# Temporaries of the last token pair and the hidden-activation tiles of the Winograd MLP: which tag they draw slots from and when they are allocated

A Trainium2 kernel in Tile, reviewed for correctness before it was run.

## The reference

~~~python
import math
import jax, jax.numpy as jnp
from jax import lax
import numpy as np
D_MODEL = 1024
BATCH = 1
SEQ = 1024
DEPTH = 2
HEAD_DIM = 64
MIX_W = D_MODEL
MIX_HALF = MIX_W // 2
FOX_HEADS = MIX_HALF // HEAD_DIM
FOX_W = FOX_HEADS * HEAD_DIM
SSD_HD = HEAD_DIM
SSD_HEADS = MIX_HALF // SSD_HD
SSD_W = SSD_HEADS * SSD_HD
SSD_GROUPS = 2
SSD_STATE = 64
SSD_CONV = 4
SSD_CONV_DIM = SSD_W + 2 * SSD_GROUPS * SSD_STATE
SSD_CHUNK = 128
SB_HEADS = MIX_HALF // HEAD_DIM
SB_W = SB_HEADS * HEAD_DIM
GLA_HEADS = 4
GLA_DV = MIX_HALF // GLA_HEADS
GLA_DK = GLA_DV // 2
GLA_RANK = 16
GLA_CHUNK = 16
GLA_GATE_NORM = 16.0
D_FF = 4 * D_MODEL
Q_BLOCK = 128
EPS = 1e-5
N_EVEN = (DEPTH + 1) // 2
N_ODD = DEPTH // 2
AB_SPLITS = (FOX_W, FOX_W, FOX_W, FOX_HEADS, SSD_W, SSD_CONV_DIM, SSD_HEADS)
AB_IN = sum(AB_SPLITS)
CD_SPLITS = (SB_W, SB_W, SB_W, GLA_HEADS * GLA_DK, GLA_HEADS * GLA_DK,
             GLA_HEADS * GLA_DV, GLA_RANK, GLA_HEADS * GLA_DV)
CD_IN = sum(CD_SPLITS)
kernel_name = 'hybrid_fox_ssd_stickbreak_gla_trunk'
def _split(h, sizes):
    idx = [int(i) for i in np.cumsum(sizes)[:-1]]
    return jnp.split(h, idx, axis=-1)
def rms_norm(x, w):
    xf = x.astype(jnp.float32)
    y = xf * lax.rsqrt(jnp.mean(xf * xf, axis=-1, keepdims=True) + EPS)
    return (y * w.astype(jnp.float32)).astype(x.dtype)
def _to_heads(t, n_heads):
    b, l, _ = t.shape
    return t.reshape(b, l, n_heads, -1).transpose(0, 2, 1, 3)
def _from_heads(t):
    b, h, l, d = t.shape
    return t.transpose(0, 2, 1, 3).reshape(b, l, h * d)
def _gather_blocks(out):
    nb, b, h, q, d = out.shape
    return out.transpose(1, 2, 0, 3, 4).reshape(b, h, nb * q, d)
def forgetting_attention(q, k, v, log_f):
    L = q.shape[2]
    scale = HEAD_DIM ** -0.5
    F = jnp.cumsum(log_f, axis=-1)
    key_pos = jnp.arange(L)
    def block(i):
        start = i * Q_BLOCK
        qb = lax.dynamic_slice_in_dim(q, start, Q_BLOCK, axis=2)
        Fb = lax.dynamic_slice_in_dim(F, start, Q_BLOCK, axis=2)
        s = jnp.einsum('bhqd,bhkd->bhqk', qb, k).astype(jnp.float32) * scale
        s = s + Fb[..., :, None] - F[..., None, :]
        qpos = start + jnp.arange(Q_BLOCK)
        mask = qpos[:, None] >= key_pos[None, :]
        p = jax.nn.softmax(jnp.where(mask, s, -jnp.inf), axis=-1)
        return jnp.einsum('bhqk,bhkd->bhqd', p.astype(v.dtype), v)
    return _gather_blocks(lax.map(block, jnp.arange(L // Q_BLOCK)))
def stick_breaking_attention(q, k, v):
    L = q.shape[2]
    scale = HEAD_DIM ** -0.5
    key_pos = jnp.arange(L)
    def block(i):
        start = i * Q_BLOCK
        qb = lax.dynamic_slice_in_dim(q, start, Q_BLOCK, axis=2)
        z = jnp.einsum('bhqd,bhkd->bhqk', qb, k).astype(jnp.float32) * scale
        qpos = start + jnp.arange(Q_BLOCK)
        mask = key_pos[None, :] < qpos[:, None]
        log_beta = jax.nn.log_sigmoid(z)
        log_rest = jnp.where(mask, jax.nn.log_sigmoid(-z), 0.0)
        suffix = lax.cumsum(log_rest, axis=3, reverse=True) - log_rest
        a = jnp.where(mask, jnp.exp(log_beta + suffix), 0.0)
        return jnp.einsum('bhqk,bhkd->bhqd', a.astype(v.dtype), v)
    return _gather_blocks(lax.map(block, jnp.arange(L // Q_BLOCK)))
def causal_depthwise_conv(x, w, b):
    c = x.shape[-1]
    y = lax.conv_general_dilated(
        x, w[:, None, :].astype(x.dtype), window_strides=(1,),
        padding=[(w.shape[0] - 1, 0)], dimension_numbers=('NWC', 'WIO', 'NWC'),
        feature_group_count=c)
    return y + b.astype(x.dtype)
def _chunk_recurrence(decay, local):
    def step(s, inp):
        d, loc = inp
        return s * d + loc, s
    init = jnp.zeros_like(local[:, 0])
    _, prev = lax.scan(step, init, (jnp.moveaxis(decay, 1, 0), jnp.moveaxis(local, 1, 0)))
    return jnp.moveaxis(prev, 0, 1)
def ssd_chunked(x, dt, A, Bm, Cm, d_skip):
    b, L, H, P = x.shape
    rep = H // SSD_GROUPS
    Q = SSD_CHUNK
    nc = L // Q
    Bh = jnp.repeat(Bm, rep, axis=2).reshape(b, nc, Q, H, SSD_STATE)
    Ch = jnp.repeat(Cm, rep, axis=2).reshape(b, nc, Q, H, SSD_STATE)
    xc = x.reshape(b, nc, Q, H, P)
    dtc = dt.reshape(b, nc, Q, H)
    xdt = xc * dtc[..., None]
    a_cum = jnp.cumsum(dtc * A, axis=2)
    causal = (jnp.arange(Q)[:, None] >= jnp.arange(Q)[None, :])[:, :, None]
    seg = a_cum[:, :, :, None, :] - a_cum[:, :, None, :, :]
    lmat = jnp.exp(jnp.where(causal, seg, -jnp.inf))
    scores = jnp.einsum('bclhn,bcshn->bclsh', Ch, Bh) * lmat
    y_diag = jnp.einsum('bclsh,bcshp->bclhp', scores, xdt)
    decay_to_end = jnp.exp(a_cum[:, :, -1:, :] - a_cum)
    local = jnp.einsum('bcshn,bcsh,bcshp->bchpn', Bh, decay_to_end, xdt)
    chunk_decay = jnp.exp(a_cum[:, :, -1, :])[..., None, None]
    prev = _chunk_recurrence(chunk_decay, local)
    y_off = jnp.einsum('bclhn,bchpn,bclh->bclhp', Ch, prev, jnp.exp(a_cum))
    y = y_diag + y_off + d_skip[None, None, None, :, None] * xc
    return y.reshape(b, L, H, P)
def gla_chunked(q, k, v, log_a):
    b, L, H, K = q.shape
    V = v.shape[-1]
    Q = GLA_CHUNK
    nc = L // Q
    qc = q.reshape(b, nc, Q, H, K)
    kc = k.reshape(b, nc, Q, H, K)
    vc = v.reshape(b, nc, Q, H, V)
    g = jnp.cumsum(log_a.reshape(b, nc, Q, H, K), axis=2)
    causal = (jnp.arange(Q)[:, None] >= jnp.arange(Q)[None, :])[:, :, None, None]
    rel = g[:, :, :, None] - g[:, :, None, :]
    decay = jnp.exp(jnp.where(causal, rel, -jnp.inf))
    attn = jnp.einsum('bcthk,bcshk,bctshk->bctsh', qc, kc, decay)
    o_intra = jnp.einsum('bctsh,bcshv->bcthv', attn, vc)
    g_last = g[:, :, -1]
    k_dec = kc * jnp.exp(g_last[:, :, None] - g)
    local = jnp.einsum('bcshk,bcshv->bchkv', k_dec, vc)
    prev = _chunk_recurrence(jnp.exp(g_last)[..., None], local)
    o_inter = jnp.einsum('bcthk,bchkv->bcthv', qc * jnp.exp(g), prev)
    return (o_intra + o_inter).reshape(b, L, H, V)
def mixer_fox_ssd(h, w_in, f_bias, conv_w, conv_b, dt_bias, a_log, d_skip, ssd_norm_w, w_out):
    b, L, _ = h.shape
    proj = h @ w_in
    fq, fk, fv, f_logit, z, xbc, dt_raw = _split(proj, AB_SPLITS)
    log_f = jax.nn.log_sigmoid((f_logit + f_bias).astype(jnp.float32)).transpose(0, 2, 1)
    y_fox = forgetting_attention(_to_heads(fq, FOX_HEADS), _to_heads(fk, FOX_HEADS),
                                 _to_heads(fv, FOX_HEADS), log_f)
    y_fox = _from_heads(y_fox)
    xbc = jax.nn.silu(causal_depthwise_conv(xbc, conv_w, conv_b))
    xs, bm, cm = _split(xbc, (SSD_W, SSD_GROUPS * SSD_STATE, SSD_GROUPS * SSD_STATE))
    dt = jax.nn.softplus((dt_raw + dt_bias).astype(jnp.float32))
    A = -jnp.exp(a_log.astype(jnp.float32))
    y = ssd_chunked(xs.reshape(b, L, SSD_HEADS, SSD_HD), dt, A,
                    bm.reshape(b, L, SSD_GROUPS, SSD_STATE),
                    cm.reshape(b, L, SSD_GROUPS, SSD_STATE), d_skip.astype(jnp.float32))
    y = y.reshape(b, L, SSD_W) * jax.nn.silu(z.astype(jnp.float32))
    y = rms_norm(y.reshape(b, L, SSD_GROUPS, SSD_W // SSD_GROUPS),
                 ssd_norm_w.reshape(SSD_GROUPS, SSD_W // SSD_GROUPS)).reshape(b, L, SSD_W)
    cat = jnp.concatenate([y_fox.astype(h.dtype), y.astype(h.dtype)], axis=-1)
    return cat @ w_out
def mixer_sb_gla(h, w_in, gate_w2, gate_b, gla_norm_w, w_out):
    b, L, _ = h.shape
    proj = h @ w_in
    sq, sk, sv, gq, gk, gv, g_low, gr = _split(proj, CD_SPLITS)
    y_sb = _from_heads(stick_breaking_attention(_to_heads(sq, SB_HEADS), _to_heads(sk, SB_HEADS),
                                                _to_heads(sv, SB_HEADS)))
    gate_logits = (g_low @ gate_w2 + gate_b).astype(jnp.float32).reshape(b, L, GLA_HEADS, GLA_DK)
    log_a = jax.nn.log_sigmoid(gate_logits) / GLA_GATE_NORM
    o = gla_chunked(gq.reshape(b, L, GLA_HEADS, GLA_DK) * (GLA_DK ** -0.5),
                    gk.reshape(b, L, GLA_HEADS, GLA_DK),
                    gv.reshape(b, L, GLA_HEADS, GLA_DV), log_a)
    o = rms_norm(o, gla_norm_w).reshape(b, L, GLA_HEADS * GLA_DV) * jax.nn.silu(gr)
    cat = jnp.concatenate([y_sb.astype(h.dtype), o.astype(h.dtype)], axis=-1)
    return cat @ w_out
def squared_relu_mlp(h, w_up, w_down):
    u = jax.nn.relu(h @ w_up)
    return (u * u) @ w_down
def setup_inputs(seed: int = 0) -> dict:
    key = jax.random.key(seed)
    ks = jax.random.split(key, 20)
    f32 = jnp.float32
    def nrm(k, shape, fan):
        return jax.random.normal(k, shape, f32) * (fan ** -0.5)
    def gain(k, shape):
        return 1.0 + 0.02 * jax.random.normal(k, shape, f32)
    x = jax.random.normal(ks[0], (BATCH, SEQ, D_MODEL), f32)
    norm_mix = gain(ks[1], (DEPTH, D_MODEL))
    norm_mlp = gain(ks[2], (DEPTH, D_MODEL))
    norm_final = gain(ks[3], (D_MODEL,))
    w_in_ab = nrm(ks[4], (N_EVEN, D_MODEL, AB_IN), D_MODEL)
    fox_f_bias = jax.random.uniform(ks[5], (N_EVEN, FOX_HEADS), f32, 1.0, 4.0)
    ssd_conv_w = nrm(ks[6], (N_EVEN, SSD_CONV, SSD_CONV_DIM), SSD_CONV)
    ssd_conv_b = 0.02 * jax.random.normal(ks[7], (N_EVEN, SSD_CONV_DIM), f32)
    dt0 = jnp.exp(jax.random.uniform(ks[8], (N_EVEN, SSD_HEADS), f32,
                                     math.log(1e-3), math.log(1e-1)))
    ssd_dt_bias = dt0 + jnp.log(-jnp.expm1(-dt0))
    ssd_a_log = jnp.log(jax.random.uniform(ks[9], (N_EVEN, SSD_HEADS), f32, 1.0, 16.0))
    ssd_d = gain(ks[10], (N_EVEN, SSD_HEADS))
    ssd_norm = gain(ks[11], (N_EVEN, SSD_W))
    w_out_ab = nrm(ks[12], (N_EVEN, MIX_W, D_MODEL), MIX_W)
    w_in_cd = nrm(ks[13], (N_ODD, D_MODEL, CD_IN), D_MODEL)
    gla_gate_w2 = nrm(ks[14], (N_ODD, GLA_RANK, GLA_HEADS * GLA_DK), GLA_RANK)
    gla_gate_b = 0.02 * jax.random.normal(ks[15], (N_ODD, GLA_HEADS * GLA_DK), f32)
    gla_norm = gain(ks[16], (N_ODD, GLA_DV))
    w_out_cd = nrm(ks[17], (N_ODD, MIX_W, D_MODEL), MIX_W)
    w_mlp_up = nrm(ks[18], (DEPTH, D_MODEL, D_FF), D_MODEL)
    w_mlp_down = nrm(ks[19], (DEPTH, D_FF, D_MODEL), D_FF)
    return {'x': x, 'norm_mix': norm_mix, 'norm_mlp': norm_mlp, 'norm_final': norm_final,
            'w_in_ab': w_in_ab, 'fox_f_bias': fox_f_bias, 'ssd_conv_w': ssd_conv_w,
            'ssd_conv_b': ssd_conv_b, 'ssd_dt_bias': ssd_dt_bias, 'ssd_a_log': ssd_a_log,
            'ssd_d': ssd_d, 'ssd_norm': ssd_norm, 'w_out_ab': w_out_ab,
            'w_in_cd': w_in_cd, 'gla_gate_w2': gla_gate_w2, 'gla_gate_b': gla_gate_b,
            'gla_norm': gla_norm, 'w_out_cd': w_out_cd,
            'w_mlp_up': w_mlp_up, 'w_mlp_down': w_mlp_down}
def reference(x, norm_mix, norm_mlp, norm_final, w_in_ab, fox_f_bias, ssd_conv_w, ssd_conv_b,
              ssd_dt_bias, ssd_a_log, ssd_d, ssd_norm, w_out_ab, w_in_cd, gla_gate_w2,
              gla_gate_b, gla_norm, w_out_cd, w_mlp_up, w_mlp_down):
    h = x
    for i in range(DEPTH):
        j = i // 2
        u = rms_norm(h, norm_mix[i])
        if i % 2 == 0:
            mix = mixer_fox_ssd(u, w_in_ab[j], fox_f_bias[j], ssd_conv_w[j], ssd_conv_b[j],
                                ssd_dt_bias[j], ssd_a_log[j], ssd_d[j], ssd_norm[j], w_out_ab[j])
        else:
            mix = mixer_sb_gla(u, w_in_cd[j], gla_gate_w2[j], gla_gate_b[j], gla_norm[j],
                               w_out_cd[j])
        h = h + mix.astype(h.dtype)
        u = rms_norm(h, norm_mlp[i])
        h = h + squared_relu_mlp(u, w_mlp_up[i], w_mlp_down[i]).astype(h.dtype)
    return rms_norm(h, norm_final)
_first_inputs = setup_inputs
def setup_inputs(seed=0):
    import zlib
    import numpy as np
    out = dict(_first_inputs(seed))
    spreads = {}
    factors = {'norm_final': 3.004,
     'ssd_conv_b': 3.228,
     'ssd_d': 7.773,
     'ssd_norm': 3.981,
     'gla_gate_b': 8.0,
     'gla_norm': 8.0}
    for name, (base, spread) in spreads.items():
        noise = np.random.default_rng([zlib.crc32(name.encode()), seed]).standard_normal(out[name].shape)
        drawn = base * np.exp(spread * noise) if base else spread * noise
        out[name] = __import__('jax').numpy.asarray(drawn.astype(out[name].dtype))
    for name, factor in factors.items():
        out[name] = (out[name] * factor).astype(out[name].dtype)
    return out
_narrow_inputs = setup_inputs
def setup_inputs(seed=0):
    out = dict(_narrow_inputs(seed))
    wider = {'norm_mlp': 4.04, 'norm_final': 3.37, 'ssd_d': 3.47, 'gla_norm': 4.33}
    for name, times in wider.items():
        mean = out[name].mean()
        out[name] = (mean + times * (out[name] - mean)).astype(out[name].dtype)
    return out
_drawn_inputs = setup_inputs
def setup_inputs(seed=0):
    import zlib
    import numpy as np
    out = dict(_drawn_inputs(seed))
    spreads = {}
    factors = {}
    for name, (base, spread) in spreads.items():
        noise = np.random.default_rng([zlib.crc32(name.encode()), seed]).standard_normal(out[name].shape)
        drawn = base * np.exp(spread * noise) if base else spread * noise
        out[name] = __import__('jax').numpy.asarray(drawn.astype(out[name].dtype))
    for name, factor in factors.items():
        out[name] = (out[name] * factor).astype(out[name].dtype)
    return out
~~~

## The kernel before

This version deadlocked:

~~~text
DeadlockException: Deadlock detected!
Tile E_2440_11214 (needed by I-11215, InstDMACopy from kernel.py::263) is waiting for a slot of tag 'E' of pool 'f0' (bufs=1); all of that tag's slots are held by E_1283_5084.
Tile f_1430_6238 (needed by I-6299, InstTensorTensor from kernel.py::297) is waiting for a slot of tag 'f' of pool 'f0' (bufs=5); all of that tag's slots are held by f_1428_6235, f_1429_6237, f_1438_6252, f_1440_6267, f_1449_6291.
Tile raw_1474_6432 (needed by I-6433, InstDMACopy from kernel.py::75) is waiting for a slot of tag 'raw' of pool 'wp' (bufs=5); all of that tag's slots are held by raw_1432_6240, raw_1442_6282, raw_1443_6284, raw_1468_6420, raw_1471_6426.
If the tiles on a line above must be live at the same time, raise bufs= for their tag or give some of them another tag.
  line 935, in kernel: with tile.TileContext(nc) as tc:
~~~

Parts that the change does not touch are left out, as marked.

~~~python
from contextlib import ExitStack
import concourse.bass as bass
import concourse.tile as tile
from concourse import mybir
from concourse.masks import make_identity
from concourse._compat import with_exitstack
F32 = mybir.dt.float32
F32R = mybir.dt.float32r
I32 = mybir.dt.int32
AF = mybir.ActivationFunctionType
ALU = mybir.AluOpType
PSUM = bass.MemoryType.PSUM
DRAM = bass.MemoryType.DRAM
P = 128
T = 1024
D = 1024
NTB = T // P
NKC = D // P
HF = 512
EPS = 1e-5
BIG = 1.0e30
WH = 528
NWH = 6
NRAW = 5
NORM_ACT = (4, 6)
NB = {"mm": 3, "sc": 2, "tr": 2, "av": 1}
class Net:
    def __init__(self, tc, ctx):
# ... lines 29 to 32 left out
        open_ = lambda **k: ctx.enter_context(tc.tile_pool(**k))
# ... lines 34 to 45 left out
    def t(self, pool, shape, tag, dt=F32, bufs=None):
        self.n += 1
        k = {} if bufs is None else {"bufs": bufs}
        return pool.tile(list(shape), dt, tag=tag, name=f"{tag}_{self.n}", **k)
    def mm(self):
        self.turn += 1
        x = "msmsa"[self.turn % 5] if self.free else "m"
        if x == "s":
            return self.sc()
# ... lines 55 to 76 left out
    def wsplit(self, src, n, pool=None):
# ... lines 78 to 80 left out
        elif pool == "raw":
            hi, lo = (self.t(self.wp, [P, WH], "raw", F32R, bufs=NRAW)[:, :n] for _ in range(2))
        else:
            hi = self.t(pool, [P, n], "wxh", F32R, bufs=2)
            lo = self.t(pool, [P, n], "wxl", F32R, bufs=2)
        self.split(hi, lo, src)
        return hi, lo
    def parts(self, srcs, a, b, per, pool=None):
        out = []
        for i in range(0, a, per):
            r = self.raw([(c0, c1, s[:, i:i + per]) for c0, c1, s in srcs], per, b)
            x = self.wsplit(r, per * b, pool if i >= a - 2 * per else None)
            x = [y.rearrange("p (a b) -> p a b", a=per) for y in x]
            out += [(x[0][:, k], x[1][:, k]) for k in range(per)]
        return out
    def rstd(self, pool, ssq, n, w):
        nc = self.nc
        ms = self.t(pool, [P, w], "ms", bufs=2)
        nc.vector.tensor_scalar(ms, ssq, 1.0 / n, EPS, ALU.mult, ALU.add)
        rs = self.t(pool, [P, w], "rs", bufs=2)
        nc.gpsimd.tensor_tensor(rs, ms, self.mhalf[:, :w], op=ALU.pow)
        return rs
    def normed(self, pool, src, w, out):
        nc = self.nc
        ssq = self.t(pool, [P, 1], "ssq", bufs=2)
        nc.scalar.activation(out, src, AF.Square, accum_out=ssq)
        rs = self.rstd(pool, ssq, D, 1)
        nc.vector.scalar_tensor_tensor(out, src, rs, w, ALU.mult, ALU.mult)
    def norm_T(self, pool, src, w, tb, xn=None):
        nc = self.nc
        xn = self.t(pool, [P, D], "xn", bufs=2) if xn is None else xn
        self.normed(pool, src, w, xn)
        hf, o = tb // 4, (tb % 4) * P
        for g in range(2):
            ps = self.tr()
            for k in range(4):
                kc = 4 * g + k
                nc.tensor.transpose(ps[:, k * P:(k + 1) * P], xn[:, kc * P:(kc + 1) * P], self.ident)
            v = ps.rearrange("p (k t) -> p k t", k=4)
            self.split(self.uh[hf][:, 4 * g:4 * g + 4, o:o + P],
                       self.ul[hf][:, 4 * g:4 * g + 4, o:o + P], v)
    def projA(self, w, c0, evict):
        v = w[:, c0:c0 + P].rearrange("(k p) c -> p k c", p=P)
        ws = self.parts([(0, P, v)], NKC, P, 4)
        nc = self.nc
        for hf in range(2):
            ps = self.mm()
            for kc in range(NKC):
                wh, wl = ws[kc]
                for i, (a, b) in enumerate(((wh, self.uh), (wh, self.ul), (wl, self.uh))):
                    nc.tensor.matmul(ps, a, b[hf][:, kc], start=kc == 0 and i == 0,
                                     stop=kc == NKC - 1 and i == 2)
            evict(hf, ps)
    def group(self, srcs, n):
        return self.parts(srcs, NKC, n, 2)
    def mulB(self, ws, tb, n):
        nc = self.nc
        hf, o = tb // 4, (tb % 4) * P
        ps = self.mm()[:, :n]
        for kc in range(NKC):
            wh, wl = ws[kc]
            uh, ul = self.uh[hf][:, kc, o:o + P], self.ul[hf][:, kc, o:o + P]
            for i, (a, b) in enumerate(((uh, wh), (uh, wl), (ul, wh))):
                nc.tensor.matmul(ps, a, b, start=kc == 0 and i == 0,
                                 stop=kc == NKC - 1 and i == 2)
        return ps
    def whole(self, w, c0, pool):
        v = w[:, c0:c0 + HF].rearrange("(k p) c -> p k c", p=P)
        return self.parts([(0, HF, v)], NKC, HF, 1, pool)
    def qk_pair(self, w, cq, ck):
        nc = self.nc
        qs = [self.t(self.qp, [P, T], f"qs{e}", F32R) for e in range(2)]
        kh = [self.t(self.qp, [P, T], f"kh{e}", F32R) for e in range(2)]
        kl = self.t(self.qp, [P, T], "kl", F32R)
        def put_q(hf, ps):
            hs = slice(hf * HF, (hf + 1) * HF)
            for e in range(2):
                own, oth = slice(64 * e, 64 * e + 64), slice(64 - 64 * e, 128 - 64 * e)
                nc.scalar.mul(qs[e][own, hs], ps[own], 0.125)
                nc.vector.scalar_tensor_tensor(qs[e][oth, hs], ps[own], 0.125,
                                               qs[e][own, hs].bitcast(F32), ALU.mult, ALU.subtract)
        def put_k(hf, ps):
            hs = slice(hf * HF, (hf + 1) * HF)
            for e in range(2):
                own, oth = slice(64 * e, 64 * e + 64), slice(64 - 64 * e, 128 - 64 * e)
                nc.scalar.copy(kh[e][own, hs], ps[own])
                nc.scalar.copy(kh[e][oth, hs], ps[own])
                nc.vector.tensor_tensor(out=kl[own, hs], in0=ps[own],
                                        in1=kh[e][own, hs].bitcast(F32), op=ALU.subtract)
        self.projA(w, cq, put_q)
        self.projA(w, ck, put_k)
        return qs, kh, kl
    def v_tiles(self):
        return [self.t(self.qp, [P, T], "v", F32R, bufs=8).rearrange("p (h d) -> p h d", d=P)
                for _ in range(NTB)]
    def put_v(self, v, tb, h0, n, ps):
        x = ps.rearrange("p (h d) -> p h d", d=64)
        y = v[tb][:, h0:h0 + n]
        self.split(y[:, :, 0:64], y[:, :, 64:128], x)
    def attend(self, pool, p, qkt, v, rows, catT):
        nc = self.nc
        qs, kh, kl = qkt
        for e in range(2):
            h, own = 2 * p + e, slice(64 * e, 64 * e + 64)
            for hf in range(2):
                av = self.av()
                nj = 4 * hf + 4
                probs = []
                for i in range(4 * hf, nj):
                    n = (i + 1) * P
                    ts = slice(i * P, (i + 1) * P)
                    chunks = []
                    for c in range(0, n, HF):
                        m = min(HF, n - c)
                        ps = self.sc()
                        nc.tensor.matmul(ps[:, :m], qs[e][:, ts], kh[e][:, c:c + m],
                                         start=True, stop=False)
                        nc.tensor.matmul(ps[:, :m], qs[e][own, ts], kl[own, c:c + m],
                                         start=False, stop=True)
                        chunks.append((c, m, ps))
                    probs.append(rows(h, i, n, chunks))
                lag = []
                def apply(j, o, halves):
                    for k, x in enumerate(halves):
                        nc.tensor.matmul(av[:, o:], v[j][:, h], x[:, o:],
                                         start=j == 0 and k == 0, stop=j == nj - 1 and k == 1)
                for j in range(nj):
                    o = max(j - 4 * hf, 0) * P
                    ps = self.tr()
                    for i in range(max(j, 4 * hf), nj):
                        k = i - 4 * hf
                        nc.tensor.transpose(ps[:, k * P:(k + 1) * P],
                                            probs[k][:, j * P:(j + 1) * P], self.ident)
                    ph = self.t(pool, [P, HF], "ph", F32R, bufs=3)
                    pl = self.t(pool, [P, HF], "pl", F32R, bufs=3)
                    self.split(ph[:, o:], pl[:, o:], ps[:, o:])
                    lag.append((j, o, (ph, pl)))
                    if len(lag) > 2:
                        apply(*lag.pop(0))
                for x in lag:
                    apply(*x)
                lo = self.t(pool, [64, HF], "ylo", bufs=1)
                nc.scalar.copy(lo, av[64:128])
                y = self.t(pool, [64, HF], "y", bufs=1)
                nc.vector.tensor_tensor(out=y, in0=av[0:64], in1=lo, op=ALU.add)
                nc.sync.dma_start(catT[p, own, hf * HF:(hf + 1) * HF], y)
    def prob_tile(self, pool, i, n):
        return self.t(pool, [P, n], f"pr{i}", bufs=1)
    def load_cat(self, pool, tag, catT, hf):
        for kc in range(4):
            raw = self.t(pool, [P, HF], tag, bufs=2)
            self.nc.sync.dma_start(raw, catT[kc, :, hf * HF:(hf + 1) * HF])
            self.split(self.uh[hf][:, kc], self.ul[hf][:, kc], raw)
    def residual(self, hpool, res):
        h = [self.t(hpool, [P, D], f"h{tb}") for tb in range(NTB)]
        for tb in range(NTB):
            self.nc.sync.dma_start(h[tb], res[tb * P:(tb + 1) * P, :])
        return h
    def out_proj(self, h, w, done):
        nc = self.nc
        self.free = True
        v = w.rearrange("(k p) c -> p k c", p=P)
        def add(ws, tb, g):
            ps = self.mulB(ws, tb, 256)
            s = h[tb][:, g * 256:(g + 1) * 256]
            nc.vector.tensor_tensor(out=s, in0=s, in1=ps, op=ALU.add)
        def group(g, pool=None):
            return self.parts([(0, 256, v[:, :, g * 256:(g + 1) * 256])], NKC, 256, 2, pool)
        for g in range(2):
            ws = group(g)
            for tb in range(NTB):
                add(ws, tb, g)
        ws = [group(2), group(3, "raw")]
        for t in range(4):
            for g in range(2):
                for tb in (t, t + 4):
                    add(ws[g], tb, 2 + g)
            late = done(t)
        return late
    def scratch(self, pool, w):
        x = self.t(pool, [P, 2, 3, 4, HF], "E", F32R).bitcast(F32)
        x = x.rearrange("p a b (c u) t -> p (a b c) (u t)", u=2)
        self.nc.sync.dma_start(x[:, 0], w.partition_broadcast(P))
        return [x[:, i] for i in range(12)]
    def norm_S(self, pool, h, w, E):
        nc = self.nc
        row = self.row(pool, w, "q4", 4)
        F = lambda: self.t(pool, [P, HF], "f", bufs=5)
        v4 = lambda x: x.rearrange("p (k t) -> p k t", k=4)
        def pair(t):
            cs = slice(t * P, (t + 1) * P)
            def put(src, hi, lo):
                self.split(hi, lo, v4(src))
            def banks(tb, get):
                xn = self.t(pool, [P, D], "q4", bufs=4)
                self.normed(pool, h[tb], row, xn)
                out = []
                for g in range(2):
                    ps = get()
                    for k in range(4):
                        kc = 4 * g + k
                        nc.tensor.transpose(ps[:, k * P:(k + 1) * P], xn[:, kc * P:(kc + 1) * P],
                                            self.ident)
                    out.append(ps)
                return out
            b11, b21 = banks(t, self.tr)
            put(b11, self.uh[0][:, 0:4, cs], self.ul[0][:, 0:4, cs])
            put(b21, self.uh[0][:, 4:8, cs], self.ul[0][:, 4:8, cs])
            b12, b22 = banks(t + 4, self.sc)
            c12 = F()
            nc.scalar.copy(c12, b12)
            t1, t2 = F(), F()
            t34 = self.t(pool, [P, 2, HF], "q4", bufs=4) if t == 3 else (F(), F())
            t3, t4 = (t34[:, 0], t34[:, 1]) if t == 3 else t34
            def first():
                nc.vector.tensor_tensor(out=t1, in0=c12, in1=b11, op=ALU.subtract)
                nc.vector.tensor_tensor(out=t2, in0=b22, in1=t1, op=ALU.subtract)
                put(t2, E[:, 0, 0, :, cs], E[:, 1, 0, :, cs])
            def second():
                put(t1, self.uh[1][:, 0:4, cs], self.ul[1][:, 0:4, cs])
                nc.vector.tensor_tensor(out=t4, in0=b21, in1=t2, op=ALU.subtract)
                nc.vector.tensor_tensor(out=t3, in0=b22, in1=c12, op=ALU.subtract)
            late = [
                first, second,
                lambda: put(t3, E[:, 0, 1, :, cs], E[:, 1, 1, :, cs]),
                lambda: put(t4, E[:, 0, 2, :, cs], E[:, 1, 2, :, cs]),
                lambda: put(b22, self.uh[1][:, 4:8, cs], self.ul[1][:, 4:8, cs])]
            if t == 3:
                return late
            for f in late:
                f()
        return pair
    def mlp(self, pool, h, wu, wd, E, scratch, done, late):
        nc = self.nc
        G = 2 * P
        NG = wu.shape[1] // G
        F = lambda: self.t(pool, [P, HF], "f", bufs=5)
        U = self.U
        B11, B21 = [U[:, i, 0, 0:4] for i in range(2)], [U[:, i, 0, 4:8] for i in range(2)]
        T1, B22 = [U[:, i, 1, 0:4] for i in range(2)], [U[:, i, 1, 4:8] for i in range(2)]
        T2, T3, T4 = ([E[:, i, j] for i in range(2)] for j in range(3))
        def prod(ps, A, B):
            ah, al = (x.rearrange("p (k c) -> p k c", c=P) for x in A)
            for kc in range(4):
                for i, (a, b) in enumerate(((ah, B[0]), (ah, B[1]), (al, B[0]))):
                    nc.tensor.matmul(ps, a[:, kc], b[:, kc], start=kc == 0 and i == 0,
                                     stop=kc == 3 and i == 2)
            return ps
        def put(c, hT, hf, m):
            nc.scalar.activation(c, c, AF.Relu)
            nc.scalar.activation(c, c, AF.Square)
            self.split(hT[hf][0][:, m], hT[hf][1][:, m], c)
        def op(out, a, b, f):
            nc.vector.tensor_tensor(out=out, in0=a, in1=b, op=f)
        mm = lambda: self.t(self.ps, [P, HF], "mm", bufs=NB["mm"])
        def late_next():
            if late:
                late.pop(0)()
        def first(g):
            src = wu[:, g * G:(g + 1) * G].rearrange("(k p) c -> p k c", p=P)
            a11 = self.raw([(0, P, src[:, 0:4, 0:P])], 4, P)
            a12 = self.raw([(0, P, src[:, 4:8, 0:P])], 4, P)
            A11, A12 = self.wsplit(a11, HF), self.wsplit(a12, HF)
            get = self.sc if g else mm
            p1 = F()
            nc.scalar.copy(p1, prod(get(), A11, B11))
            c11 = F()
            op(c11, p1, prod(get(), A12, B21), ALU.add)
            return src, a11, a12, p1, c11
        def rest(g, src, a11, a12, p1, c11):
            a21 = self.raw([(0, P, src[:, 0:4, P:G])], 4, P)
            a22 = self.raw([(0, P, src[:, 4:8, P:G])], 4, P)
            hT = [[self.t(pool, [P, 2, HF], "q4", F32R, bufs=4) for _ in range(2)]
                  for _ in range(2)]
            s1, s2 = F(), F()
            op(s1, a21, a22, ALU.add)
            op(s2, s1, a11, ALU.subtract)
            S2 = self.wsplit(s2, HF)
            late_next()
            P6 = prod(self.tr(), S2, T2)
            S1 = self.wsplit(s1, HF)
            u2 = p1
            op(u2, p1, P6, ALU.add)
            late_next()
            P5 = prod(self.tr() if g else mm(), S1, T1)
            put(c11, hT, 0, 0)
            s3 = F()
            op(s3, a11, a21, ALU.subtract)
            S3 = self.wsplit(s3, HF)
            late_next()
            P7 = prod(self.sc(), S3, T3)
            u3 = F()
            op(u3, u2, P7, ALU.add)
            A22 = self.wsplit(a22, HF)
            late_next()
            P4 = prod(self.av(), A22, T4)
            op(u2, u2, P5, ALU.add)
            c22 = F()
            op(c22, u3, P5, ALU.add)
            put(c22, hT, 1, 1)
            s4 = s2
            op(s4, a12, s2, ALU.subtract)
            S4 = self.wsplit(s4, HF)
            late_next()
            P3 = prod(self.tr(), S4, B22)
            op(u3, u3, P4, ALU.add)
            put(u3, hT, 0, 1)
            op(u2, u2, P3, ALU.add)
            put(u2, hT, 1, 0)
            return hT
        def weights(g):
            ws = {}
            for nh in range(2):
                for m in range(2):
                    r = self.raw([(0, HF, wd[g * G + m * P:g * G + (m + 1) * P,
                                             nh * HF:(nh + 1) * HF].unsqueeze(1))], 1, HF)
                    ws[nh, m] = self.wsplit(r, HF)
            return ws
        def down(g, hT, ws):
            last = g == NG - 1
            if last:
                S = scratch()
            order = [(nh, tb) for nh in range(2) for tb in range(NTB)]
            if last:
                order = [(nh, tb) for tb in range(NTB) for nh in range(2)]
            for nh, tb in order:
                ps = self.t(self.ps, [P, HF], "mm", bufs=NB["mm"])
                hf, o = tb // 4, (tb % 4) * P
                for m in range(2):
                    a, b = (x[:, m, o:o + P] for x in hT[hf])
                    wh, wl = ws[nh, m]
                    nc.tensor.matmul(ps, a, wh, start=m == 0, stop=False)
                    nc.tensor.matmul(ps, a, wl, start=False, stop=False)
                    nc.tensor.matmul(ps, b, wh, start=False, stop=m == 1)
                s = h[tb][:, nh * HF:(nh + 1) * HF]
                nc.vector.tensor_tensor(out=s, in0=s, in1=ps, op=ALU.add)
                if last and nh == 1:
                    done(tb, S)
        cur = first(0)
        for g in range(NG):
            hT = rest(g, *cur)
            ws = weights(g)
            if g + 1 < NG:
                cur = first(g + 1)
            down(g, hT, ws)
def fox_values(net, pool, w, v, f_bias, dt_bias, x, row):
    nc, t = net.nc, net.t
    src = w.rearrange("(k p) c -> p k c", p=P)
    cols = [[(0, 256, src[:, :, 1024:1280]), (256, 264, src[:, :, 2824:2832])],
            [(0, 264, src[:, :, 1280:1544])]]
    br = t(pool, [P, 2, 8], "br")
    nc.sync.dma_start(br[:, 0], f_bias.partition_broadcast(P))
    nc.sync.dma_start(br[:, 1], dt_bias.partition_broadcast(P))
    y = t(pool, [P, 2, NTB, 8], "gy")
    for g in range(2):
        ws = net.group(cols[g], 264)
        for tb in range(NTB):
            if g == 0:
                net.norm_T(pool, x(tb), row, tb)
            ps = net.mulB(ws, tb, 264)
            net.put_v(v, tb, 4 * g, 4, ps[:, 0:256])
            nc.vector.tensor_tensor(out=y[:, 1 - g, tb], in0=ps[:, 256:264], in1=br[:, 1 - g],
                                    op=ALU.add)
    return y
def fox_gates(net, pool, y, a_log, gd, acd, dtT, acT):
    nc, t = net.nc, net.t
    nc.vector.tensor_scalar(y[:, 0], y[:, 0], -1.0, None, ALU.mult)
    e = t(pool, [P, 2, NTB, 8], "ge")
    nc.scalar.activation(e, y, AF.Abs)
    nc.scalar.activation(e, e, AF.Exp, scale=-1.0)
    d = t(pool, [P, 2, NTB, 8], "gdn")
    nc.vector.tensor_scalar(d, e, 2.0, None, ALU.add)
    nc.vector.reciprocal(d, d)
    nc.vector.tensor_tensor(out=e, in0=e, in1=d, op=ALU.mult)
    nc.vector.tensor_tensor(out=d, in0=e, in1=e, op=ALU.mult)
    r = t(pool, [P, 2, NTB, 8], "gr")
    nc.vector.tensor_scalar(r, d, 1.0 / 17.0, None, ALU.mult)
    for k in (15, 13, 11, 9, 7, 5, 3):
        nc.vector.scalar_tensor_tensor(r, r, 1.0 / k, d, ALU.add, ALU.mult)
    nc.vector.scalar_tensor_tensor(r, r, 1.0, e, ALU.add, ALU.mult)
    nc.vector.tensor_scalar(r, r, 2.0, None, ALU.mult)
    nc.vector.scalar_tensor_tensor(r, y, 0.0, r, ALU.max, ALU.add)
    sp = t(pool, [P, NTB, 64], "gsp")
    nc.vector.memset(sp, 0.0)
    nc.vector.tensor_copy(sp[:, :, 0:8], r[:, 0])
    nc.vector.tensor_copy(sp[:, :, 32:40], r[:, 1])
    nc.vector.tensor_copy(dtT, r[:, 1])
    fs = t(pool, [64, T], "fs")
    for hf in range(2):
        ps = net.tr()
        for k in range(4):
            nc.tensor.transpose(ps[:64, k * P:(k + 1) * P], sp[:, 4 * hf + k], net.ident)
        nc.scalar.copy(fs[:, hf * HF:(hf + 1) * HF], ps[:64])
    ac = t(pool, [64, 1], "acol")
    nc.sync.dma_start(ac[32:40], a_log.unsqueeze(1))
    nc.scalar.activation(ac[32:40], ac[32:40], AF.Exp)
    nc.vector.tensor_scalar(ac[32:40], ac[32:40], -1.0, None, ALU.mult)
    nc.vector.tensor_scalar(fs[32:40], fs[32:40], ac[32:40], None, ALU.mult)
    cs = t(pool, [64, T], "gcs")
    nc.vector.tensor_tensor_scan(cs[0:8], fs[0:8], fs[0:8], 0.0, ALU.add, ALU.bypass)
    for k in range(NTB):
        a, b = cs[32:40, k * P:(k + 1) * P], fs[32:40, k * P:(k + 1) * P]
        nc.vector.tensor_tensor_scan(a, b, b, 0.0, ALU.add, ALU.bypass)
    nc.sync.dma_start(gd, cs[0:8])
    nc.sync.dma_start(acd, cs[32:40])
    ps = net.tr().rearrange("p (b c) -> p b c", c=64)
    for tb in range(NTB):
        nc.tensor.transpose(ps[:, tb, 0:8], cs[32:40, tb * P:(tb + 1) * P],
                            net.ident[32:40, 32:40])
    nc.vector.tensor_copy(acT, ps[:, :, 0:8])
def fox(net, pool, w, gd, catT, v):
    nc, t = net.nc, net.t
    gb = {}
    def load(h):
        b = t(pool, [P, T], "gb", bufs=2)
        nc.sync.dma_start(b, gd[h].partition_broadcast(P))
        return b
    def rows(h, i, n, chunks):
        b = gb[h]
        last = None
        pr = net.prob_tile(pool, i, n)
        for c, k, ps in chunks:
            g = b[:, c:c + k]
            if c + k == n:
                m = t(pool, [P, HF], "gmask", bufs=2)[:, :k]
                nc.gpsimd.affine_select(m, g, [[-1, k]], ALU.is_ge, -BIG, base=i * P - c,
                                        channel_multiplier=1)
                g = m
            acc = t(pool, [P, 1], "nmax", bufs=8)
            nc.vector.tensor_tensor_reduce(pr[:, c:c + k], ps[:, :k], g, scale=-1.0,
                                           scalar=BIG if last is None else last,
                                           op0=ALU.add, op1=ALU.min, accum_out=acc)
            last = acc
        rs = t(pool, [P, 1], "rsum", bufs=8)
        nc.scalar.activation(pr, pr, AF.Exp, bias=last, scale=-1.0, accum_out=rs)
        ri = t(pool, [P, 1], "rinv", bufs=8)
        nc.vector.reciprocal(ri, rs)
        if i in NORM_ACT:
            nc.scalar.mul(pr, pr, ri)
        else:
            nc.vector.tensor_scalar(pr, pr, ri, None, ALU.mult)
        return pr
    net.free = False
    for p in range(4):
        qkt = net.qk_pair(w, p * P, HF + p * P)
        for h in (2 * p, 2 * p + 1):
            gb[h] = load(h)
        net.attend(pool, p, qkt, v, rows, catT)
@with_exitstack
def ssd(ctx, net, gpool, pool, w, dtT, acT, acd, conv_w, conv_b, d_skip, norm_w, catT):
    nc, t = net.nc, net.t
    xt = t(pool, [P, NTB, HF], "xt")
    bt = t(pool, [P, NTB, P], "bt")
    cw = t(pool, [P, 4, 6], "cw")
    for k in range(4):
        nc.sync.dma_start(cw[:, k], conv_w[k].rearrange("(m p) -> p m", p=P))
    cb = t(pool, [P, 6], "cb")
    nc.sync.dma_start(cb, conv_b.rearrange("(m p) -> p m", p=P))
    dsk = t(pool, [P, 8], "dsk")
    nc.sync.dma_start(dsk, d_skip.partition_broadcast(P))
    nw = t(pool, [P, 4], "nw")
    nc.sync.dma_start(nw, norm_w.rearrange("(m p) -> p m", p=P))
    eac = t(pool, [P, NTB, 8], "eac")
    nc.scalar.activation(eac, acT, AF.Exp)
    nac = t(pool, [P, NTB, 8], "nac")
    nc.vector.tensor_scalar(nac, acT, -1.0, None, ALU.mult)
    keep = {4: t(pool, [P, T], "BT"), 5: t(pool, [P, T], "CT")}
    conv = net.tc.tile_pool(name="conv", bufs=1, reuse_waits="tile")
    cp = conv.__enter__()
    for m in (4, 5, 0, 1, 2, 3):
        xin = t(cp, [P, T + 4], "xin", bufs=2)
        nc.vector.memset(xin[:, 0:4], 0.0)
        net.projA(w, 2056 + m * P,
                  lambda hf, ps: nc.scalar.copy(xin[:, 4 + hf * HF:4 + (hf + 1) * HF], ps))
        acc = keep[m] if m >= 4 else t(cp, [P, T], "bc", bufs=2)
        nc.vector.tensor_scalar(acc, xin[:, 1:1 + T], cw[:, 0, m:m + 1], cb[:, m:m + 1],
                                ALU.mult, ALU.add)
# ... lines 558 to 563 left out
        if m != 5:
            for hf in range(2):
                ps = net.tr()
                for k in range(4):
                    tb = 4 * hf + k
                    nc.tensor.transpose(ps[:, k * P:(k + 1) * P], acc[:, tb * P:(tb + 1) * P],
                                        net.ident)
                dst = bt[:, 4 * hf:4 * hf + 4] if m == 4 else xt[:, 4 * hf:4 * hf + 4, m * P:(m + 1) * P]
                nc.scalar.copy(dst, ps.rearrange("p (k c) -> p k c", k=4))
    bT, cT = keep[4], keep[5]
    conv.__exit__(None, None, None)
    pool = ctx.enter_context(net.tc.tile_pool(name="ssdl", bufs=1, reuse_waits="tile"))
# ... lines 576 to 663 left out
def stick(net, pool, w, catT, v):
    nc, t = net.nc, net.t
    def rows(h, i, n, chunks):
        b = net.prob_tile(pool, i, n)
        if i < 4:
            r = t(pool, [P, HF + 1], "rr0", bufs=2)[:, :n + 1]
        else:
            r = t(pool, [P, T + 1], "rr1", bufs=2)[:, :n + 1]
        for c, k, ps in chunks:
# ... lines 673 to 687 left out
def gla(ctx, net, w, gate_w2, gate_b, gla_norm, lmask, catT):
    nc, t = net.nc, net.t
    four = lambda tag, bufs=1: t(net.qp, [P, T], tag, bufs=bufs)
    gv = [four(x).rearrange("p (b c) -> p b c", b=2) for x in ("qs0", "qs1", "kh0", "kh1")]
    v = [gv[tb // 2][:, tb % 2] for tb in range(NTB)]
    ctx1 = net.tc.tile_pool(name="glg", bufs=1, reuse_waits="tile")
# ... lines 694 to 696 left out
    for g in range(2):
        ws = net.group([(0, 264, src[:, :, 2048 + 264 * g:2312 + 264 * g])], 264)
        for tb in range(NTB):
            ps = net.mulB(ws, tb, 264)
            if g == 0:
                nc.vector.tensor_copy(v[tb][:, 0:264], ps)
            else:
                nc.scalar.copy(v[tb][:, 264:512], ps[:, 0:248])
                nc.vector.tensor_copy(glt[:, tb], ps[:, 248:264])
# ... lines 706 to 735 left out
    pool = ctx.enter_context(net.tc.tile_pool(name="glr", bufs=1, reuse_waits="tile"))
# ... lines 737 to 741 left out
    for i in range(2):
        net.projA(w, 1536 + i * P,
                  lambda hf, ps: nc.scalar.mul(gq[i][:, hf * HF:(hf + 1) * HF], ps, 0.125))
        net.projA(w, 1792 + i * P,
                  lambda hf, ps: nc.scalar.copy(gk[i][:, hf * HF:(hf + 1) * HF], ps))
    zw = net.whole(w, 2576, pool)
    state = t(pool, [P, 2, P], "gstate")
    nc.vector.memset(state, 0.0)
    IG = 1.0 / 16.0
    for hf in range(2):
# ... lines 752 to 755 left out
        for i in range(2):
            q4, k4, H4 = (x[i][:, hs].rearrange("p (c l) -> p c l", l=P) for x in (gq, gk, H))
            for lev in range(7):
                b = 64 >> lev
# ... lines 760 to 762 left out
                M = t(pool, [P, HF], "gM", bufs=2)
# ... lines 764 to 773 left out
                for hh in range(2):
# ... lines 775 to 780 left out
                    if lev == 0:
                        nc.vector.tensor_tensor(out=aT[i][:, hh], in0=ps, in1=mk, op=ALU.mult)
                    else:
                        nc.vector.copy_predicated(aT[i][:, hh], mk.bitcast(I32), ps)
            for hh in range(2):
# ... lines 786 to 793 left out
            nc.scalar.activation(qd[i], H4, AF.Exp, scale=-IG)
            nc.vector.tensor_tensor(out=qd[i], in0=qd[i], in1=q4, op=ALU.mult)
            nc.vector.tensor_tensor(out=kd[i], in0=H4, in1=H4[:, :, P - 1:P].broadcast_to([P, 4, P]),
                                    op=ALU.subtract)
# ... lines 798 to 845 left out
def trunk(ctx: ExitStack, tc: tile.TileContext, x, norm_mix, norm_mlp, norm_final, w_in_ab,
# ... lines 847 to 855 left out
    with tc.tile_pool(name="g0", bufs=1, reuse_waits="tile") as gpool:
        w = w_in_ab[0]
        dtT, acT = t(gpool, [P, NTB, 8], "dtT"), t(gpool, [P, NTB, 8], "acT")
        with tc.tile_pool(name="m0v", bufs=1, reuse_waits="tile") as net.qp:
            v = net.v_tiles()
            with tc.tile_pool(name="n0", bufs=1, reuse_waits="tile") as pool:
# ... lines 862 to 871 left out
            with tc.tile_pool(name="m0a", bufs=1, reuse_waits="tile") as pool:
                fox(net, pool, w, gd, catT[0], v)
        hp = tc.tile_pool(name="h0", bufs=1, reuse_waits="tile")
        hpool = hp.__enter__()
        h = net.residual(hpool, x)
        with tc.tile_pool(name="m0s", bufs=1, reuse_waits="tile") as pool:
            ssd(net, gpool, pool, w, dtT, acT, acd, ssd_conv_w[0], ssd_conv_b[0], ssd_d[0], ssd_norm[0],
                catT[0])
        with tc.tile_pool(name="f0", bufs=1, reuse_waits="tile") as pool:
            E = t(pool, [P, 2, 3, 4, HF], "E", F32R)
            late = net.out_proj(h, w_out_ab[0], net.norm_S(pool, h, norm_mlp[0], E))
            scratch = lambda: net.scratch(pool, norm_mix[1])
            def done(tb, S):
                net.norm_T(pool, h[tb], S[0], tb, S[1 + tb])
# ... lines 886 to 889 left out
    with tc.tile_pool(name="m1v", bufs=1, reuse_waits="tile") as net.qp:
# ... lines 891 to 896 left out
        with tc.tile_pool(name="m1a", bufs=1, reuse_waits="tile") as pool:
            stick(net, pool, w, catT[1], v)
        gla(net, w, gla_gate_w2[0], gla_gate_b[0], gla_norm[0], lmask, catT[1])
    with tc.tile_pool(name="h1", bufs=1, reuse_waits="tile") as hpool:
        h = net.residual(hpool, hd)
        with tc.tile_pool(name="f1", bufs=1, reuse_waits="tile") as pool:
            E = t(pool, [P, 2, 3, 4, HF], "E", F32R)
            late = net.out_proj(h, w_out_cd[0], net.norm_S(pool, h, norm_mlp[1], E))
            scratch = lambda: net.scratch(pool, norm_final)
            def done(tb, S):
                net.normed(pool, h[tb], S[0], S[1 + tb])
                nc.sync.dma_start(out[tb * P:(tb + 1) * P, :], S[1 + tb])
            net.mlp(pool, h, w_mlp_up[1], w_mlp_down[1], E, scratch, done, late)
_INS = ['x', 'norm_mix', 'norm_mlp', 'norm_final', 'w_in_ab', 'fox_f_bias', 'ssd_conv_w',
# ... lines 911 to 922 left out
def kernel(**inputs):
# ... lines 924 to 928 left out
    for name in _INS + ["lmask"]:
        a = level_masks() if name == "lmask" else np.ascontiguousarray(inputs[name])
        arrays[f"in_{name}"] = a
        args.append(nc.dram_tensor(f"in_{name}", a.shape, mybir.dt.from_np(a.dtype),
                                   kind="ExternalInput").ap())
    args.append(nc.dram_tensor("out_0", (1, T, D), F32, kind="ExternalOutput").ap())
# ... lines 935 to 939 left out
~~~

## The change

The deferred work of the last token pair in `norm_S` overlaps the first weight group of the MLP, and its temporaries competed with the MLP's own for the five `f` slots. The change moves all four differences `t1`..`t4` of that pair into two `q4` tiles of two halves each, leaving only `c12` in `f`. The hidden tiles `hT` are now created per token half at their first `put`; the second half can take the slots that the deferred work has given back. Total SBUF use stays the same.

~~~diff
--- before.py
+++ after.py
@@ -288,11 +288,13 @@
             put(b21, self.uh[0][:, 4:8, cs], self.ul[0][:, 4:8, cs])
             b12, b22 = banks(t + 4, self.sc)
             c12 = F()
             nc.scalar.copy(c12, b12)
-            t1, t2 = F(), F()
-            t34 = self.t(pool, [P, 2, HF], "q4", bufs=4) if t == 3 else (F(), F())
-            t3, t4 = (t34[:, 0], t34[:, 1]) if t == 3 else t34
+            if t == 3:
+                two = lambda: self.t(pool, [P, 2, HF], "q4", bufs=4)
+                t1, t2, t3, t4 = (x[:, i] for x in (two(), two()) for i in range(2))
+            else:
+                t1, t2, t3, t4 = (F() for _ in range(4))
             def first():
                 nc.vector.tensor_tensor(out=t1, in0=c12, in1=b11, op=ALU.subtract)
                 nc.vector.tensor_tensor(out=t2, in0=b22, in1=t1, op=ALU.subtract)
                 put(t2, E[:, 0, 0, :, cs], E[:, 1, 0, :, cs])
@@ -328,8 +330,10 @@
             return ps
         def put(c, hT, hf, m):
             nc.scalar.activation(c, c, AF.Relu)
             nc.scalar.activation(c, c, AF.Square)
+            if hf not in hT:
+                hT[hf] = [self.t(pool, [P, 2, HF], "q4", F32R, bufs=4) for _ in range(2)]
             self.split(hT[hf][0][:, m], hT[hf][1][:, m], c)
         def op(out, a, b, f):
             nc.vector.tensor_tensor(out=out, in0=a, in1=b, op=f)
         mm = lambda: self.t(self.ps, [P, HF], "mm", bufs=NB["mm"])
@@ -349,10 +353,9 @@
             return src, a11, a12, p1, c11
         def rest(g, src, a11, a12, p1, c11):
             a21 = self.raw([(0, P, src[:, 0:4, P:G])], 4, P)
             a22 = self.raw([(0, P, src[:, 4:8, P:G])], 4, P)
-            hT = [[self.t(pool, [P, 2, HF], "q4", F32R, bufs=4) for _ in range(2)]
-                  for _ in range(2)]
+            hT = {}
             s1, s2 = F(), F()
             op(s1, a21, a22, ALU.add)
             op(s2, s1, a11, ALU.subtract)
             S2 = self.wsplit(s2, HF)
~~~

## The check

The check is the build for the chip, then a run in the instruction-level simulator with its race detector on. The run must end, and the outputs must be finite and agree with the reference within bounds. The ways it can end:

A. it passes
B. a data race: two accesses to the same memory (SBUF, PSUM or DRAM) that nothing orders, a PSUM bank conflict among them
C. a semaphore race: a wait that different increments can meet, or an increment or clear that is not ordered with a wait and can change what the wait sees
D. deadlock or hang: instructions wait on each other for ever, whether the build finds the cycle, the simulator stops, or the run times out
E. NaN or inf turns up in an output or on the way
F. wrong values: finite, but they differ from the reference by more than the check allows
G. a read of memory that was never written or still holds another tile's data, or an access out of bounds
H. the build refuses the kernel: no space, an operand or instruction that the hardware rules do not allow, or a check of the builder such as low-precision accumulation
I. the chip stops the program with an error

## The review, before the run

The old deadlock can be reconstructed from the tile numbers. First writes to `f` ran c12 (1428), p1 (1438), c11 (1440), s1 (1448), s2 (1449), t1 (1429), t2 (1430). Only s1 could be freed early, by its split. c11 could not, because its `put` needed `hT` slots that come behind `t34`, which waits for t2. The test is therefore whether every tag fits when the code runs in written order, since first writes within a tag keep that order.

**Tag `f` (5).**
- Pairs t=0..2 use c12, t1, t2, t4, t3, exactly five, all freed inside `pair`. This is unchanged.
- For t=3 only c12 stays. `first(0)` adds p1 and c11, and `rest(0)` adds s1 and s2, which makes five.
- The late `first` and `second` now take no `f` slot.
- `second` frees c12 through t3, `S1 = self.wsplit(s1, HF)` frees s1, and `put(c11, hT, 0, 0)` frees c11.
- s3, u3 and c22 then join p1 and s2, at most five even if s3 lingers. Later groups start without c12 and need less.

**Tag `q4` (4), the place that deserves the least trust.**
- `row` and every `xn` are dead after the transposes of token block 7.
- The order is then X (t1, t2) in `first`, Y (t4, t3) in `second`, two tiles for `hT[0]` at `put(c11…)`, and two for `hT[1]` at `put(c22, hT, 1, 1)`.
- At `hT[0]` the count is X, Y and two more, which is four.
- X ends with the split of t1 and `t4 = b21 - t2`, both in `second`. Y ends with the fourth late item, the put of t4, which runs before P4.
- `put(c22…)` follows P4, so both slots are free. For later groups `down(g)` precedes `rest(g+1)`, so four hidden tiles fit.

**PSUM.**
- `tr`: b11 is freed by t1 before P6, and b21 by t4 before P3. P5 uses `mm` when g is 0.
- `sc`: b12 is freed by the c12 copy, so P7 fits beside b22. b22 ends before P3.
- 3+2+2+1 gives eight banks. Each vector subtraction reads at most one PSUM tensor, as the Trainium skill's PSUM page requires.

**Weight and scratch tags.** Split pairs peak at six: four from `weights(g)` and two from `first(g+1)`. `group(3, "raw")` peaks at five raw slots and frees them before the MLP in code order. The second `E` comes after the last P4, P6 and P7. The stalled `E` and `raw` in the message are followers of the `f` stall.

**Data order.** T2 is written before P6, T1 before P5, T3 before P7, T4 before P4 and B22 before P3, each by the late item just ahead. The framework derives the semaphores from these accesses, and none is set by hand. Overwriting column block `cs` of `uh` and `ul` follows all four column groups for token blocks t and t+4.

**Algebra.** t4 is the negative of Winograd's T4, so adding P4 gives C21. C12 is u2+P5+P3. C22 is u3+P5, taken before u3 is changed. The half and row indices passed to `put` match.

**Python and shapes.** The generator unpacks X[:,0], X[:,1], Y[:,0], Y[:,1], each `[P, HF]`, and `v4` applies to them as it did to `t34`. `hT` is a dict keyed by 0 and 1, and all four `(hf, m)` blocks are written before `down` reads `hT[hf]`.

**Space.** No tag grows, and `q4` tiles stay 4 KiB. The visible f0-phase buffers come to about 205 KiB, against roughly 208 KiB usable per the Trainium skill's SBUF page. That is tight but unchanged.

What remains open is the code behind the old stall, which the failed build never validated, and the hidden lines.

Chances: A 86%, B 2%, C 1%, D 5%, E 1%, F 2%, G 1%, H 2%, I 0%.

Forecast: A

## The result

The version passed the check.

## Why

The printed stall shows what the change had to cure. `f_1430` was created before `f_1438`, yet the former waited while the latter held a slot. Slots therefore go by first write, not by the place of the `tile()` call.

Creation order gives c12 1428, t1 1429, t2 1430, `t34` 1431, p1 1438, c11 1440, s1 1448 and s2 1449. First writes to `f` run c12, p1, c11, s1, s2, then t1 and t2 at the first `late_next()`.

The waiter is t2, and all five holders (c12, t1, p1, c11, s2) come before it in code order. The lines that would free them come after it:
- c12 is last read by the t3 subtraction in `second`, which reads b22 behind the t2 subtraction. t1 is read by the waiting t2 subtraction itself, and last by `put(t1, ...)`.
- c11 is last read by `put(c11, hT, 0, 0)`, whose `q4` tiles follow `t34`, and `t34` needs t2.
- p1 lives on as `u2`, and s2 lives on as `s4`.

s1 could leave early through `S1 = self.wsplit(s1, HF)`, which is how t1 got a slot but t2 did not.

The two other waits follow from this one. `raw_1432` and `raw_1442` are a11 and a21, both read by `op(s3, a11, a21, ALU.subtract)`, and s3 comes after t2 in tag `f`. `E_2440` is the scratch of the last group.

**Tag `f` now.** Only c12 of the last pair remains. With p1, c11, s1 and s2 that makes exactly five, and the late items ask for none. Before s3, `second` ends c12, the S1 split ends s1, and `put(c11...)` ends c11.

**Tag `q4` now.** The order is X (t1, t2), Y (t4, t3), two tiles of `hT[0]`, then two of `hT[1]`. The first four fill the tag. X ends in `second`. Y ends with the fourth late item, which runs before `P4 = prod(self.av(), A22, T4)`. `put(c22, hT, 1, 1)` comes after that, so both slots are free.

**Late items.** There are five items and five `late_next()` calls in the first `rest`. Each write of T2, T1, T3, T4 and B22 precedes the product that reads it, so the tracked dependencies order them.

**Slips that would break it (not run).** If `second` and the late items after it moved after `put(c22...)`, P5, P7 and P4 would come before the last pair's writes of T1, T3 and T4, and Y's first write would come behind `hT[1]`. The second tile of `hT[1]` would wait for X, and X would wait for `t4 = b21 - t2`, which writes Y. That is a cycle. With a sixth item put ahead of the last one, the last pair's part of B22 would be written only in the next group, after P3 had read it.

**Not settled.** No run has only one half of the change. By the first-write rule, creating `hT` inside `put` leaves the order of first writes as it was, so moving t1 and t2 to `q4` is very likely the half that cured the stall. The pass shows that all tags fit in the built order, but not with how much room.

## On a chip

The pass leaves open the chip's timing and the exact rounding of its activation results, since no chip run is shown. The Trainium skill's ScalarE page says activation tables are generated to a per-function error budget, so the margin against the reference on a chip would have to be measured.

## The review in hindsight

The forecast was right. The step that decided it was reading the tile numbers of the old message back into names and listing the first writes to `f` in code order. That showed which five tiles held the tag, and that removing t1 and t2 leaves exactly five. The second deciding step was the `q4` count of X, Y and `hT[0]`, with Y ended by the fourth late item before `put(c22, hT, 1, 1)`.

There are two small flaws. The review never said that moving the creation of `hT` into `put` leaves the first writes in the same order, although its own premise about first writes implies it. It also gave about 205 KiB of visible buffers without showing the sum, and some of the relevant lines are left out, so that figure cannot be checked in full. Its remark that the code behind the stall had never been validated was fair, and the pass has now closed it.

## What to carry to other kernels

When deferred work shares a tag with the code it overlaps, list the tag's first writes in code order and find the line that ends each holder. If every holder can end only after the waiter has run, directly or through the order of another tag, the build deadlocks, as the earlier version here did. When temporaries move to another tag, count that tag the same way through the whole overlap. In a message with several waits, look for the one whose release depends on itself, because the others may only follow from it.
